# A change to a kernel

A Trainium2 kernel in raw Bass. Each change is traced through the code before it is run; then its result is given, and at the end why.

## The inputs

From the reference program:

~~~python
D_MODEL = 1024
BATCH = 1
SEQ = 256
DEPTH = 2
GRID_W = 64
CTX_LEN = 256
N_MIXERS = 2
HEAD_DIM = 64
NORM_EPS = 1e-6
ATTN_SCALE = HEAD_DIM ** -0.5
A_HEADS = 16
A_KV_HEADS = 4
A_GROUP = A_HEADS // A_KV_HEADS
A_WIDTH = A_HEADS * HEAD_DIM
A_KV_WIDTH = A_KV_HEADS * HEAD_DIM
A_IN = 2 * A_WIDTH + 2 * A_KV_WIDTH
ROPE_THETA = 10000.0
ROPE_AXIS_DIM = HEAD_DIM // 2
ROPE_HALF = ROPE_AXIS_DIM // 2
Q_BLOCK = 128
B_HEADS = 16
B_WIDTH = B_HEADS * HEAD_DIM
B_IN = 4 * B_WIDTH
WIN_R = 8
WIN_C = 16
N_A_LAYERS = (DEPTH + N_MIXERS - 1) // N_MIXERS
N_B_LAYERS = DEPTH // N_MIXERS
N_HEADS = 16
HEAD_DIM_2 = D_MODEL // N_HEADS
MOBA_BLOCK = 256
MOBA_TOPK = 3
N_BUCKETS = 32
MAX_DISTANCE = 128
D_FF = 2816
N_EXPERTS = 8
TOP_K = 2
D_FF_EXPERT = 3584
N_DENSE = (DEPTH + 1) // 2
N_MOE = DEPTH // 2
RMS_EPS = 1e-6
NEG_BIG = -1e30
_drawn_inputs = setup_inputs
def setup_inputs(seed=0):
    out = dict(first_inputs(seed))
    for name, value in second_inputs(seed + 1).items():
        if name != "x":
            out[name + "_2"] = value
    return out
def setup_inputs(seed=0):
    import zlib
    import numpy as np
    out = dict(_drawn_inputs(seed))
    spreads = {}
    factors = {'norm_g': 8.0,
     'a_q_norm_g': 4.456,
     'a_k_norm_g': 8.0,
     'b_rpb': 34.095,
     'final_norm_2': 7.937}
    for name, (base, spread) in spreads.items():
        noise = np.random.default_rng([zlib.crc32(name.encode()), seed]).standard_normal(out[name].shape)
        drawn = base * np.exp(spread * noise) if base else spread * noise
        out[name] = __import__('jax').numpy.asarray(drawn.astype(out[name].dtype))
    for name, factor in factors.items():
        out[name] = (out[name] * factor).astype(out[name].dtype)
    return out
~~~

## The kernel

This version passes the check below. Parts that the changes do not touch are left out, as marked.

~~~python
from contextlib import ExitStack
import numpy as np
import concourse.bass as bass
from concourse import mybir
ALU = mybir.AluOpType
ACT = mybir.ActivationFunctionType
AX = mybir.AxisListType
F32 = mybir.dt.float32
F32R = mybir.dt.float32r
I32 = mybir.dt.int32
U32 = mybir.dt.uint32
P = 128
D = 1024
CH = D // P
# ... lines 15 to 19 left out
GRID_W = 64
# ... lines 21 to 33 left out
TILE = 32
# ... lines 35 to 52 left out
def shape_constants():
# ... lines 54 to 62 left out
    c0 = np.clip(col - 8, 0, GRID_W - 16)[:, None]
# ... lines 64 to 85 left out
def build(nc, A, out):
# ... lines 87 to 93 left out
    units, at, unit_at = [], {}, {}
    def one_unit(name, w, cb, half):
        at.setdefault(name, len(units))
        unit_at[name, cb, half] = len(units)
# ... lines 98 to 130 left out
        for half in range(2):
# ... lines 132 to 162 left out
    def splits_before(n):
        return sum(m < n for m in whole_units)
    def beyond(m, n):
        return whole_units[min(splits_before(m + 1) + n, len(whole_units)) - 1] + 1
# ... lines 167 to 204 left out
    last_unit = {k: unit_at[k, len(v) - 1, 1] for k, v in blocks_of.items()}
# ... lines 206 to 208 left out
    OUT_PAIRS = {6: ([(0, 0), (0, 1)], [(1, 0), (1, 1)], [(2, 0), (2, 1)]), 7: ([(3, 0), (3, 1)], [(4, 0)], []),
                 8: ([(5, 0)], [], []), 9: ([(4, 1), (5, 1), (6, 0), (6, 1)], [], []), 10: ([(7, 0), (7, 1)], [], [])}
    def fill(st, j, part=None):
# ... lines 212 to 220 left out
    def pairs_at(j, part=None):
        parts = OUT_PAIRS.get(j, ([], [], []))
        return parts[part] if part is not None else parts[0] + parts[1] + parts[2]
    def step_unit(name, pos, half):
        return unit_at[name, BLOCK_ORDER[name][pos] if name in BLOCK_ORDER else pos, half]
# ... lines 226 to 245 left out
    def emptied_by(g):
        return group_engine[g], group_engine[:g + 1].count(group_engine[g])
    top = ExitStack()
    with top:
        semaphores = {}
        def sem(name):
            if name not in semaphores:
                semaphores[name] = top.enter_context(nc.semaphore(name))
            return semaphores[name]
        def sb(name, shape, dt=F32, ctx=top):
            return ctx.enter_context(nc.sbuf_tensor(name, shape, dt))
        bank = [top.enter_context(nc.psum_tensor(f"bank{i}", [P, 512], F32)) for i in range(8)]
# ... lines 258 to 285 left out
        h_hi = sb("h_hi", [P, CH, 2 * TOK], F32R, ahead)
        h_lo = sb("h_lo", [P, CH, 2 * TOK], F32R, ahead)
# ... lines 288 to 401 left out
        def hidden_chunks(p, j):
            q0, n = hidden_rows[CH * p + j]
# ... lines 404 to 413 left out
        def result_bank(t, last=False):
# ... lines 415 to 442 left out
        hi_ready, lo_ready, w_used = sem("w_hi_ready"), sem("w_lo_ready"), sem("w_used")
# ... lines 444 to 446 left out
        emptied = {"act": sem("bank_emptied_act"), "dve": sem("bank_emptied_dve")}
# ... lines 448 to 472 left out
        def query_operand(st, h, q0):
            par = h % 2 * HD
            return {"a": q_a, "b": q_b}.get(st, q_2)[par:par + HD, h // 2, q0:q0 + P]
        def key_operand(st, h, k0, n):
            par = h % 2 * HD
            if st == "a":
                return k_a[par:par + HD, h // 4, k0:k0 + n]
            return (k_b if st == "b" else k_2)[par:par + HD, h // 2, k0:k0 + n]
# ... lines 481 to 484 left out
        norm_tiles = {"n0": 4, "n1": 4, "f1": 2, "n2": 2, "n3": 2, "n4": 2, "n5": 2, "n6": 2}
# ... lines 486 to 500 left out
        stage_sem = {role: sem(role) for role in signals}
        def reached(st, role, n):
            stages = list(signals[role])
            return stage_sem[role], sum(signals[role][s] for s in stages[:stages.index(st)]) + n
        S_BANK = {"a": [4, 5, 6, 3], "b": [4, 5], "s": [4, 5], "m": [4, 5]}
# ... lines 506 to 560 left out
        def _(sp):
            def load_unit(n):
                ap, a = units[n]
                if n >= NRAW + NFIRST:
                    m = raw_unit_before(n)
                    if m in whole_units:
                        sp.wait_ge(lo_ready, splits_before(m + 1))
# ... lines 568 to 584 left out
            def load_t5_bias():
                sp.wait_ge(sem("t5_rows_stored"), 16)
                for h in range(HEADS):
                    for t, c0, n, dst in t5_bias(h):
# ... lines 589 to 602 left out
            for n in range(NS):
                if n == 2:
                    for tokens, src in ((slice(0, TT), A["x"]), (slice(TT, 2 * TT), A["ctx"])):
                        sp.dma_start(xs[:, tokens, :], src[0].rearrange("(t p) d -> p t d", p=P)).then_inc(sem("x_landed"), 16)
                if n == step_unit("b_in", 5, 0):
                    sp.wait_ge(*reached("n1", "transposed", CH))
# ... lines 609 to 617 left out
                if n == at["o1"]:
                    wait_used(sp, last_unit["ff"])
# ... lines 620 to 628 left out
            for m in range(7, 10):
                sp.wait_ge(lo_ready, splits_before(NS - 9 + m))
# ... lines 631 to 649 left out
        def _(act):
# ... lines 651 to 670 left out
            def split(upto):
                while state["split"] < min(upto, NS):
                    m = state["split"]
                    state["split"] += 1
                    if m not in whole_units:
                        continue
                    act.wait_ge(*raw_landed(m))
                    if splits_before(m) >= NSPLIT:
                        wait_used(act, whole_units[splits_before(m) - NSPLIT])
                    nc.scalar.activation(w_hi[:, split_slot(m), :], raw_unit(m), ACT.Copy).then_inc(hi_ready, 1)
# ... lines 681 to 688 left out
            nc.scalar.activation(prob[0:HEADS, 0, 0:TOK], bank[7][0:HEADS, 0:TOK], ACT.Copy).then_inc(sem("t5_copied"), 1)
            act.wait_ge(sem("t5_copied"), 1)
            act.wait_ge(sem("cleared"), 5)
            act.dma_start(scratch, prob[0:HEADS, 0, 0:T5W]).then_inc(sem("t5_rows_stored"), 16)
            def keep_mod_row(q):
                l, blocks = MODS[q]
                wait_used(act, unit_at[f"mod{l}", blocks[1], 1])
# ... lines 696 to 707 left out
            def norm(st, tiles, x_done, read_before, midway=None):
                if x_done:
                    norm_squares(st, tiles, x_done)
                if read_before is not None:
# ... lines 712 to 718 stand in the diff
                        act.wait_ge(sem("gain_ready"), 2 * l + c // 4 + 1)
                        if c >= 2:
                            act.wait_ge(*reached(st, "h_lo", c - 1))
                        for w in range(tiles // TT):
                            cols = slice(w * TOK, (w + 1) * TOK)
                            last = nc.scalar.activation(work[:, c % 2, cols], bank[4 + c % 4][:, cols], ACT.Identity,
                                                        bias=mod[:, l, c, w:w + 1], scale=gain[:, l, c, w:w + 1])
                        last.then_inc(sem("h_full_odd"), 1)
                        act.wait_ge(sem("h_full_odd"), CH // 2 * l + c // 2 + 1)
                    else:
                        act.wait_ge(*reached(st, "h_full", c // 2 + 1 if l is not None else c + 1))
                    nc.scalar.activation(h_hi[:, c, 0:tiles * P], work[:, c % 2, 0:tiles * P], ACT.Copy).then_inc(stage_sem["h_hi"], 1)
            def late_norm(st, read_before):
# ... lines 732 to 735 left out
                for c in range(CH):
                    act.wait_ge(*reached(st, "transposed", c + 1))
                    nc.scalar.activation(h_hi[:, c, 0:TOK], late_turned(c), ACT.Copy, scale=late_gain(st, c)).then_inc(stage_sem["h_hi"], 1)
# ... lines 739 to 744 left out
            def evacuate(name, pos, i, evac):
# ... lines 746 to 748 left out
                evac(cb, i, bank[g % 4]).then_inc(emptied["act"], 1)
            def linear(name, blocks, evac, after=None):
                for pos in range(blocks):
                    split(beyond(step_unit(name, pos, 1), 2))
# ... lines 753 to 756 left out
            def attention_by_two(st):
                plan = plans[st]
                ends, n = group_ends(st), len(plan)
                for j in range(n // 2 + 6):
                    for i in (2 * j, 2 * j + 1):
                        if i >= n:
                            continue
                        s = bank[S_BANK[st][i % 4]]
# ... lines 765 to 767 left out
                        for g, (t, q0, k0, nk, c0) in enumerate(plan[i][1]):
                            last = nc.scalar.activation(prob_slot(i)[:, c0:c0 + nk], s[:, c0:c0 + nk], ACT.Exp,
# ... lines 770 to 783 left out
            def attention_b(evac):
                plan = plans["b"]
                for j in range(B_ROUNDS + 3):
# ... lines 787 to 789 left out
                    for u, i in ((2 * j - 2, 2 * j), (2 * j - 1, 2 * j + 1)):
                        if 0 <= u < len(plan):
# ... lines 792 to 795 left out
                        if i < len(plan):
# ... lines 797 to 799 left out
                            nc.scalar.activation(prob_slot(i), bank[S_BANK["b"][i % 2]][:], ACT.Exp, bias=negmax[:, i % 4, 0:1],
# ... lines 801 to 806 left out
            def attention_filled(st, evac):
                if st == "s":
                    nc.scalar.preload_act_table_set("natural_log_exp_and_others")
                def evacuate_part(j, part):
                    for name, pos, half, i in fill(st, j, part):
                        if half and QKV_ORDER[pos] >= 4:
                            evacuate(name, pos, i, evac)
                for j in range(PAIRS + 3):
                    units_now = (2 * j, 2 * j + 1) if j < PAIRS else ()
                    evacuate_part(j - 1, 2)
                    if st == "s":
                        for i in units_now:
                            act.wait_ge(*reached("s", "scores", i + 1))
                            nc.scalar.activation(softplus_slot(i), bank[S_BANK["s"][i % 2]][:, 0:T5W], ACT.Abs).then_inc(sem("s_abs"), 1)
# ... lines 821 to 826 left out
                    else:
                        for i in units_now:
# ... lines 829 to 831 left out
                            for g, (t, q0, k0, nk, c0) in enumerate(plans["m"][i][1]):
                                last = nc.scalar.activation(prob_slot(i)[:, c0:c0 + nk], bank[S_BANK["m"][i % 2]][:, c0:c0 + nk], ACT.Exp,
# ... lines 834 to 849 left out
                            act.wait_ge(sem("s_log_weight"), i + 1)
                            nc.scalar.activation(weight_slot(i), weight_slot(i), ACT.Exp).then_inc(stage_sem["prob"], 1)
                    split(units_by(st, j))
            norm_squares("n0", 4, lambda t: (sem("x_landed"), 32))
# ... lines 854 to 861 stand in the diff
                if cb < 3:
                    j = 4 * cb + i
                    if j >= 3:
                        act.wait_ge(sem("a_qk_normed"), j - 2)
# ... lines 866 to 873 left out
            def turn_a(cb):
                mods("a_in", cb)
                if 1 <= cb <= 3:
                    for tt in range(4):
# ... lines 878 to 880 left out
                        cols = slice(tt * P, (tt + 1) * P)
# ... lines 882 to 884 left out
                            last = nc.scalar.activation(k_a[:, :, cols], src, ACT.Copy)
                        last.then_inc(sem("a_qk_kept"), 1)
            linear("a_in", 5, evac_a, turn_a)
            attention_by_two("a")
# ... lines 889 to 895 stand in the diff
            def evac_b(cb, i, b):
                c = cb % 2 * 4 + i
                if cb < 2:
                    return nc.scalar.activation(q_b[:, c, :].rearrange("p (t n) -> p t n", t=TT), flipped(b),
# ... lines 900 to 917 left out
            def linear_qk(name):
                for pos in range(2):
                    split(beyond(step_unit(name, pos, 1), 2))
# ... lines 921 to 926 left out
            g0 = group_at["ff"]
            for j in range(HF):
                split(ff_at[1, j] + 3)
                act.wait_ge(emptied["dve"], emptied_by(g0 + 2 * j)[1])
# ... lines 931 to 1012 left out
        def _(dve):
# ... lines 1014 to 1019 left out
            def split(upto):
                while state["split"] < min(upto, NS):
                    m = state["split"]
                    state["split"] += 1
                    if m not in whole_units:
                        continue
                    dve.wait_ge(hi_ready, splits_before(m + 1))
                    nc.vector.tensor_tensor(w_lo[:, split_slot(m), :], raw_unit(m),
                                            w_hi[:, split_slot(m), :].bitcast(F32), ALU.subtract).then_inc(lo_ready, 1)
                while state["split"] < NS and state["split"] not in whole_units:
                    state["split"] += 1
# ... lines 1031 to 1058 left out
            def add_mod_bias(q):
# ... lines 1060 to 1066 left out
                last.then_inc(sem("mod_ready"), 1)
            def gains(l, half):
                n = 2 * l + half + 1
                dve.wait_ge(sem("mod_ready"), n)
                c = slice(4 * half, 4 * half + 4)
# ... lines 1072 to 1087 left out
            def late_norm(st):
                for c in range(CH):
                    dve.wait_ge(*reached(st, "h_hi", c + 1))
                    nc.vector.scalar_tensor_tensor(h_lo[:, c, 0:TOK], late_turned(c), late_gain(st, c), h_hi[:, c, 0:TOK].bitcast(F32),
                                                   ALU.mult, ALU.subtract).then_inc(stage_sem["h_lo"], 1)
# ... lines 1093 to 1099 left out
            def evacuate_qk(name, pos, i, flip):
# ... lines 1101 to 1110 left out
                ins.then_inc(emptied["dve"], 1)
            def norm(st, tiles, scale, shift, read_before, midway=None, early=None):
                if st != "n0":
                    norm_diag(st, tiles)
                if st == "n1":
                    split(beyond(last_unit["a_out"], 2))
# ... lines 1117 to 1120 left out
                def rest(c):
                    dve.wait_ge(*reached(st, "h_hi", c + 1))
                    if not (shared and c % 2):
                        dve.wait_ge(*reached(st, "h_full", c // 2 + 1 if shared else c + 1))
                    nc.vector.tensor_tensor(h_lo[:, c, 0:width], work[:, c % 2, 0:width],
                                            h_hi[:, c, 0:width].bitcast(F32), ALU.subtract).then_inc(stage_sem["h_lo"], 1)
                for c in range(CH):
                    if shared and c % 2:
# ... lines 1129 to 1135 stand in the diff
                        dve.wait_ge(*reached(st, "h_lo", c - 1))
                    for w in range(tiles // TT):
                        cols = slice(w * TOK, (w + 1) * TOK)
                        if shift:
                            last = nc.vector.tensor_scalar(work[:, c % 2, cols], bank[4 + c % 4][:, cols], scale(c, w),
                                                           shift(c, w), ALU.mult, ALU.add)
                        else:
                            last = nc.vector.tensor_scalar(work[:, c % 2, cols], bank[4 + c % 4][:, cols], scale(c, w),
                                                           None, ALU.mult)
# ... lines 1145 to 1152 stand in the diff
                    dve.wait_ge(sem("gate_spread"), n + 1)
                    if n < 4:
                        dve.wait_ge(sem("gate_bias_landed"), 32)
                    else:
# ... lines 1157 to 1159 left out
            def attention_by_two(st, gate, read_before):
                plan = plans[st]
                ends, n = group_ends(st), len(plan)
                wait_used(dve, read_before)
                for j in range(n // 2 + 7):
                    for i in (2 * j, 2 * j + 1):
                        if i >= n:
                            continue
                        h, segs, _ = plan[i]
                        s = bank[S_BANK[st][i % 4]]
                        dve.wait_ge(*reached(st, "scores", i + 1))
                        if i >= 4:
                            dve.wait_ge(*reached(st, "exp", i - 3))
                        nc.vector.tensor_reduce(negmax[:, i % 4, 0:len(segs)], s[:].rearrange("p (g n) -> p g n", g=len(segs)), AX.X, ALU.max,
                                                negate=True).then_inc(stage_sem["negmax"], 1)
                    if 0 < j <= n // 2:
                        u = 2 * (j - 1)
                        segs = plan[u][1]
                        two = slice(u % 4, u % 4 + 2)
                        dve.wait_ge(*reached(st, "exp", u + 2))
                        then(nc.vector.reciprocal(inv[:, two, 0:len(segs)], total[:, two, 0:len(segs)]), "dve_step")
                        for i in (u, u + 1):
                            for g, (t, q0, k0, nk, c0) in enumerate(segs):
                                pr = prob_slot(i)[:, c0:c0 + nk]
# ... lines 1184 to 1200 left out
            def attention_b(gate):
                plan = plans["b"]
                for j in range(B_ROUNDS + 3):
                    if j < B_ROUNDS:
                        for i in (2 * j, 2 * j + 1):
                            h, segs, _ = plan[i]
                            s = bank[S_BANK["b"][i % 2]]
                            dve.wait_ge(*reached("b", "scores", i + 1))
                            dve.wait_ge(sem("b_bias_ready"), h + 1)
                            nc.vector.tensor_tensor(s[:, 0:TOK], s[:, 0:TOK], near_bias(h)[:, segs[0][0], :], ALU.add)\
# ... lines 1211 to 1216 left out
                        two = slice(u % 4, u % 4 + 2)
# ... lines 1218 to 1234 left out
            def attention_filled(st, gate):
                def evacuate_part(j, part):
                    for name, pos, half, i in fill(st, j, part):
                        if half and QKV_ORDER[pos] < 4:
                            evacuate_qk(name, pos, i, st == "m")
                for j in range(PAIRS + 3):
# ... lines 1241 to 1249 left out
                    if st == "s":
                        for i in units_now:
                            a, s = softplus_slot(i), bank[S_BANK["s"][i % 2]]
# ... lines 1253 to 1262 left out
                        for i in units_now:
                            o, s = weight_slot(i), bank[S_BANK["s"][i % 2]]
                            dve.wait_ge(sem("s_softplus"), i + 1)
                            nc.vector.tensor_tensor(o, s[:, 0:T5W], o, ALU.subtract).then_inc(sem("s_log_weight"), 1)
                    else:
                        for i in units_now:
                            h, segs, _ = plans["m"][i]
                            s = bank[S_BANK["m"][i % 2]]
                            dve.wait_ge(sem("t5_bias_landed"), 32 * HEADS)
                            dve.wait_ge(*reached("m", "scores", i + 1))
                            for t, c0, nk, b in t5_bias(h):
                                ins = nc.vector.tensor_tensor(s[:, c0:c0 + nk], s[:, c0:c0 + nk], b, ALU.add)
                            ins.then_inc(sem("m_bias_used"), 1)
                        for i in units_now:
                            s = bank[S_BANK["m"][i % 2]]
# ... lines 1278 to 1280 left out
                            for g, (t, q0, k0, nk, c0) in enumerate(plans["m"][i][1]):
                                last = nc.vector.tensor_reduce(negmax[:, i % 4, g:g + 1], s[:, c0:c0 + nk], AX.X, ALU.max, negate=True)
# ... lines 1283 to 1294 left out
                    if st == "m" and units_now:
                        u = 2 * j
                        two, segs = slice(u % 4, u % 4 + 2), plans["m"][u][1]
                        dve.wait_ge(*reached("m", "exp", u + 2))
                        then(nc.vector.reciprocal(inv[:, two, 0:len(segs)], total[:, two, 0:len(segs)]), "dve_step")
                        for i in units_now:
                            for g, (t, q0, k0, nk, c0) in enumerate(segs):
                                pr = prob_slot(i)[:, c0:c0 + nk]
# ... lines 1303 to 1307 left out
            def residual(name, st, tiles, gates):
                g0 = group_at[name]
                for cb in range(2):
                    split(at[name] + 4 if name in ("b_out", "o0", "o1") else beyond(unit_at[name, cb, 1], 1 if (name, cb) == ("a_out", 1) else 2))
                    cols = slice(cb * 512, (cb + 1) * 512)
                    for t in range(tiles):
                        g = g0 + cb * tiles + t
                        dve.wait_ge(product, g + 1)
                        x = xs[:, t, cols]
                        if (name, cb, t) == ("a_out", 1, 1):
                            add_mod_bias(4)
                            gains(1, 1)
                        if gates:
                            tmp = work[:, g % 2, :]
                            if g - g0 >= 2:
                                dve.wait_ge(sem(st + "_x_done"), g - g0 - 1)
                            ins = nc.vector.tensor_tensor(tmp, bank[g % 4][:], gate_b[:, gates(t), cols], ALU.mult)
                            ins.then_inc(emptied["dve"], 1)
                            dve.wait_ge(emptied["dve"], emptied_by(g)[1])
                            ins = nc.vector.tensor_tensor(x, x, tmp, ALU.add)
                        else:
                            ins = nc.vector.tensor_tensor(x, x, bank[g % 4][:], ALU.add)
                            ins.then_inc(emptied["dve"], 1)
                            continue
# ... lines 1332 to 1337 stand in the diff
            def second_half():
                split(unit_at["a_in", 0, 1] + 1)
                add_mod_bias(1)
                gains(0, 1)
            norm("n0", 4, lambda c, w: gain[:, 0, c, w:w + 1], lambda c, w: mod[:, 0, c, w:w + 1], None, second_half,
                 lambda: split(unit_at["a_in", 0, 0] + 1))
            for cb in range(5):
                split(beyond(unit_at["a_in", cb, 1], 1))
                ahead_to = beyond(unit_at["a_in", cb, 1], 2)
# ... lines 1347 to 1353 left out
                for tt in range(4):
# ... lines 1355 to 1358 left out
                    dve.wait_ge(emptied["act"], group_at["a_in"] + j + 1)
# ... lines 1360 to 1394 left out
                    split(min(state["split"] + 1, beyond(unit_at["a_in", cb, 1], 3) if tt >= TT else ahead_to))
# ... lines 1396 to 1398 left out
            dve.wait_ge(emptied["act"], group_at["a_out"])
            attention_by_two("a", gate_a, last_unit["a_in"])
# ... lines 1401 to 1403 left out
            residual("a_out", "a", 4, lambda t: t // TT)
            norm("n1", 4, lambda c, w: gain[:, 1, c, w:w + 1], lambda c, w: mod[:, 1, c, w:w + 1], last_unit["a_out"])
            for pos in range(7):
                split(beyond(step_unit("b_in", pos, 1), 2))
# ... lines 1408 to 1412 left out
            dve.wait_ge(emptied["act"], emptied_by(group_at["b_in"] + 27)[1])
# ... lines 1414 to 1448 left out
            g0 = group_at["ff"]
            by_tokens = lambda ap: ap.rearrange("p (a n) -> p a n", a=2)
            root_twice = root_row.unsqueeze(1).broadcast_to([P, 2, TOK])
            for j in range(HF):
# ... lines 1453 to 1455 left out
                dve.wait_ge(product, g0 + 2 * j + 1)
                if j >= 2:
                    dve.wait_ge(sem("ff_hid"), j - 1)
                nc.vector.tensor_tensor(by_tokens(hid_s[:, j % 2, :]), by_tokens(bank[(g0 + 2 * j) % 4][:]), root_twice, ALU.mult)\
                  .then_inc(emptied["dve"], 1)
                split(ff_at[3, j] + 3)
                dve.wait_ge(product, g0 + 2 * j + 2)
# ... lines 1463 to 1465 left out
                nc.vector.tensor_tensor(by_tokens(hid_f[:, j % 2, :]), by_tokens(bank[(g0 + 2 * j + 1) % 4][:]), root_twice, ALU.mult)\
                  .then_inc(emptied["dve"], 1)
                dve.wait_ge(emptied["dve"], emptied_by(g0 + 2 * j + 1)[1])
# ... lines 1469 to 1478 left out
            for half in range(2):
                for t in range(TT):
                    if (t, half) == (1, 1):
                        wait_used(dve, last_unit["ff"])
# ... lines 1483 to 1598 left out
            def visit(v, groups, last):
# ... lines 1600 to 1614 left out
                for t in range(TT):
                    dst = pick_g[:, t, 0:groups * P].rearrange("p (a b s) -> p a b s", a=groups, b=4)
                    src = slot_number[:, 0:groups * TILE].rearrange("p (a s) -> p a s", a=groups).unsqueeze(2)
                    ins = nc.vector.tensor_scalar(dst, src.broadcast_to([P, groups, 4, TILE]), now[:, t:t + 1], now[:, 4 + t:5 + t],
# ... lines 1619 to 1658 left out
        def _(pool):
# ... lines 1660 to 1665 left out
            root("n0", 4)
# ... lines 1667 to 1677 left out
            root("n1", 4)
# ... lines 1679 to 1713 left out
            def visit(v, groups):
                rows = groups * TILE
# ... lines 1716 to 1727 left out
        def _(pe):
# ... lines 1729 to 1738 left out
            def mod_unit(q, s, half):
                l, blocks = MODS[q]
                m = unit_at[f"mod{l}", blocks[s], half]
# ... lines 1742 to 1755 left out
            def turn_mod(q):
                pe.wait_ge(sem("mod_row_ready"), q + 1)
                for i in range(4):
                    ins = nc.tensor.matmul(mod_bank(q)[:, 4 * i:4 * i + 4], mod_row[:, i * P:(i + 1) * P], spread, start=True, stop=True)
                ins.then_inc(sem("mod_turned"), 1)
            pe.wait_ge(sem("silu_c_ready"), 2)
            pe.wait_ge(sem("cleared"), 2)
            pe.wait_ge(sem("spread_landed"), 16)
            mod_units(0, 0, 1)
            turn_mod(0)
# ... lines 1766 to 1773 stand in the diff
                        last = nc.tensor.matmul(bank[4 + c % 4][:, t * P:(t + 1) * P], xs[:, t, c * P:(c + 1) * P], diag[:, t, :],
                                                start=True, stop=True)
                    last.then_inc(stage_sem["transposed"], 1)
            def late_norm(st):
                for c in range(CH):
                    if c == 0 or c == (2 if st == "n4" else 4):
                        pe.wait_ge(*late_x(st, min(c, 1)))
                    if c >= 4:
                        pe.wait_ge(*reached(st, "h_lo", c - 3))
# ... lines 1783 to 1785 left out
            def spread_root(st):
                pe.wait_ge(*reached(st, "diag", TT))
                pe.wait_ge(*reached(st, "h_lo", CH))
# ... lines 1789 to 1798 left out
            def half_group(name, pos, half, i, form, first=None, by_chunk=None):
                m = step_unit(name, pos, half)
                if i == 0:
                    pe.wait_ge(lo_ready, splits_before(m + 1))
# ... lines 1803 to 1806 left out
                if half == 0 and g >= 4:
                    pe.wait_ge(emptied[emptied_by(g - 4)[0]], emptied_by(g - 4)[1])
                b = bank[g % 4]
                for c in range(4):
                    k = 4 * half + c
                    if by_chunk:
                        pe.wait_ge(*reached(by_chunk, "h_lo", k + 1))
                    first_, last_ = half == 0 and c == 0, half == 1 and c == 3
                    if form[0] == "rows":
                        cols = slice(form[1] * P, (form[1] + 1) * P)
                        ins = three(b[:], h_hi[:, k, cols], h_lo[:, k, cols], hi[:, c, :], lo[:, c, :], first_, last_)
                    else:
                        cols = slice(form[1] * P, (form[1] + 1) * P)
                        ins = three(b[:, 0:form[2]], hi[:, c, cols], lo[:, c, cols], h_hi[:, k, 0:form[2]], h_lo[:, k, 0:form[2]],
                                    first_, last_)
                if half:
# ... lines 1823 to 1829 stand in the diff
                def one(part, i):
                    h = h_lo if part == 2 else h_hi
                    w = lo if part == 1 else hi
                    own = slice(i * P, (i + 1) * P)
                    start, stop = (half, c, part) == (0, 0, 0), (half, c, part) == (1, 3, 2)
                    if name == "a_in":
                        return nc.tensor.matmul(bank[i][:], h[:, k, own], w[:, c, :], start=start, stop=stop)
                    return nc.tensor.matmul(bank[i][:, 0:TOK], w[:, c, own], h[:, k, 0:TOK], start=start, stop=stop)
                if half:
                    pe.wait_ge(lo_ready, splits_before(m + 1))
                    pe.wait_ge(*reached(st, "h_lo", k + 1))
                    for i in range(4):
                        for part in range(3):
                            ins = one(part, i)
# ... lines 1844 to 1861 stand in the diff
                for cb in range(begin, blocks):
                    for half in range(2):
                        for i, f in enumerate(forms(cb)):
                            half_group(name, cb, half, i, f, reached(st, "h_lo", CH) if st and cb == 0 and half else None)
# ... lines 1866 to 1874 left out
            def out_pair(st, p, cb):
                name = filled[st][1]
                g0, half = group_at[name], p // 4
                if p + cb == 0:
                    for g in (g0 - 1, group_at[filled[st][0]] + sum(blocks_of[filled[st][0]][:5]) - 1):
                        pe.wait_ge(emptied[emptied_by(g)[0]], emptied_by(g)[1])
                m = unit_at[name, cb, half]
                if p % 4 == 0:
                    pe.wait_ge(lo_ready, splits_before(m + 1))
                pe.wait_ge(*reached(st, "out_lo", p + 1))
                hi, lo = unit_view(w_hi, m, 4), unit_view(w_lo, m, 4)
                for t in range(TT):
                    tok = slice(t * P, (t + 1) * P)
                    ins = three(bank[(g0 + cb * TT + t) % 4][:], attended(0, st, p)[:, tok], attended(1, st, p)[:, tok], hi[:, p % 4, :], lo[:, p % 4, :],
                                p == 0, p == PAIRS - 1)
                    if p == PAIRS - 1:
# ... lines 1891 to 1896 stand in the diff
                for j in range(n // 2 + 4):
                    if j < n // 2:
# ... lines 1899 to 1911 stand in the diff
                        pe.wait_ge(*reached(st, "prob", u + 1))
                        if u >= 2:
                            pe.wait_ge(*reached(st, "prob_t", u - 1))
                        for k in range(4):
# ... lines 1916 to 1918 left out
                    if 0 <= v < n:
                        p = plan[v][2]
# ... lines 1921 to 1924 left out
                        pieces = [(t, k0 // P + k, c0 + k * P, k == 0, k == nk // P - 1)
                                  for t, q0, k0, nk, c0 in plan[v][1] for k in range(nk // P)]
                        for t, chunk, c, first, end in pieces:
                            for u in (v, v + 1):
                                par = u % 2 * HD
                                last = nc.tensor.matmul(b[par:par + HD, t * P:(t + 1) * P], value_operand(st, plan[u][0], chunk),
# ... lines 1931 to 1934 left out
            def attention_b():
                plan = plans["b"]
                values = group_at["b_in"] + sum(blocks_of["b_in"][:7])
                pe.wait_ge(emptied["act"], emptied_by(values - 1)[1])
# ... lines 1939 to 1944 left out
                        last = nc.tensor.transpose(bank[T_BANK["b"][0]][:, k * P:(k + 1) * P], prob_slot(u)[:, k * P:(k + 1) * P], eye)
                    last.then_inc(stage_sem["prob_turned"], 1)
                for j in range(B_ROUNDS + 3):
# ... lines 1948 to 1957 stand in the diff
                    if 0 <= v < len(plan):
                        p = plan[v][2]
                        if v % 4 == 0 and p:
                            pe.wait_ge(*reached("b", "gated", p))
                        if p == PAIRS // 2:
                            pe.wait_ge(emptied["act"], emptied_by(values + 3)[1])
                        pe.wait_ge(*reached("b", "prob_t", v + 2))
                        b = bank[O_BANK["b"][0]]
                        t, q0, k0, nk, c0 = plan[v][1][0]
                        for chunk in range(4):
                            for u in (v, v + 1):
                                par = u % 2 * HD
                                last = nc.tensor.matmul(b[par:par + HD, t * P:(t + 1) * P], value_operand("b", plan[u][0], k0 // P + chunk),
# ... lines 1971 to 1979 left out
            def attention_filled(st):
                name = filled[st][0]
                g0 = group_at[name]
                def evacuated(blocks):
                    who, n = emptied_by(g0 + sum(blocks_of[name][:blocks]) - 1)
                    return emptied[who], n
                def pieces(j, part):
                    for piece in fill(st, j, part):
                        half_group(*piece, qkv_form(piece[1], piece[3]))
                    for p, cb in pairs_at(j, part):
# ... lines 1990 to 1998 left out
                def weighted_sums(p):
# ... lines 2000 to 2005 left out
                    chunks = [(t, k0 // P + c, c0 + c * P, c == 0, c == nk // P - 1)
                              for t, q0, k0, nk, c0 in plans[st][2 * p][1] for c in range(nk // P)]
                    for n, (t, chunk, c0, first, end) in enumerate(chunks):
                        for u in (2 * p, 2 * p + 1):
                            par = u % 2 * HD
                            last = nc.tensor.matmul(b[par:par + HD, t * P:(t + 1) * P], value_operand(st, u, chunk),
                                                    prob_t_slot(u)[:, c0:c0 + P], start=first, stop=end)
                            if n + 1 == len(chunks):
                                last.then_inc(stage_sem["mixed"], 1)
                for j in range(PAIRS + 3):
                    if j in (0, PAIRS // 2):
                        pe.wait_ge(*evacuated(2 if j == 0 else 5))
                    if j < PAIRS:
                        if j:
# ... lines 2020 to 2030 stand in the diff
                                nc.tensor.matmul(last_keys, future[:, 0:P], future[:, P:2 * P].unsqueeze(1).broadcast_to([P, 2, P]),
                                                 start=False, stop=True).then_inc(stage_sem["scores"], 1)
                    if 0 <= j - 2 < PAIRS:
# ... lines 2034 to 2041 left out
            def spread_gates(w, n0):
                pe.wait_ge(sem("gate_sel_ready"), 1)
                for half in range(2):
                    nc.tensor.matmul(bank[4 + (n0 + half) % 4][:], gate_sel[:, 2 * half + w, :], gate_row[:],
                                     start=True, stop=True).then_inc(sem("gate_spread"), 1)
# ... lines 2047 to 2067 stand in the diff
                turn_qk(cb)
                if cb == 3:
                    turn_mod(3)
            def turn_qk(cb):
# ... lines 2072 to 2082 left out
            linear("a_in", 5, lambda cb: rows(4) if cb < 3 else cols(2 * TOK), turn_a, begin=1)
            pe.wait_ge(sem("a_qk_kept"), 12)
            pe.wait_ge(sem("mod_ready"), 3)
            pe.wait_ge(emptied["act"], group_at["a_out"])
# ... lines 2087 to 2089 left out
            def mods_in_a_out(cb, half, i):
                if cb == 1 and (half, i) == (0, 3):
                    mod_units(*mods_between["a_out", 1])
                if cb == 1 and (half, i) == (1, 0):
                    turn_mod(4)
            linear("a_out", 2, lambda cb: rows(4), lambda cb: mods_done("a_out", cb), between=mods_in_a_out)
            pe.wait_ge(sem("gate_ready"), 4)
# ... lines 2097 to 2104 stand in the diff
                mods_done("b_in", pos)
                if pos == 3:
                    pe.wait_ge(sem("mod_row_ready"), 6)
                    spread_gates(0, 4)
# ... lines 2109 to 2117 left out
            g0 = group_at["ff"]
            def ff_out(j):
                m = ff_at[2, j]
                pe.wait_ge(lo_ready, splits_before(m + 1))
                pe.wait_ge(sem("ff_hid_lo"), j + 1)
                hi, lo = unit_view(w_hi, m, 2), unit_view(w_lo, m, 2)
                for half in range(2):
                    for t in range(TT):
                        for c in range(2):
                            tok = slice(c * TOK + t * P, c * TOK + (t + 1) * P)
                            n = slice(half * 512, (half + 1) * 512)
# ... lines 2129 to 2133 left out
            for j in range(HF):
                for kind in (1, 3):
                    m = ff_at[kind, j]
                    g = g0 + 2 * j + (kind == 3)
                    pe.wait_ge(lo_ready, splits_before(m + 1))
                    who, n = emptied_by(g - 4)
                    pe.wait_ge(emptied[who], n)
                    hi, lo = unit_view(w_hi, m, 8), unit_view(w_lo, m, 8)
                    for i in range(2):
                        for c in range(CH):
                            if g == g0 and i == 0:
                                pe.wait_ge(*reached("n3", "h_lo", c + 1))
                            f = slice(i * P, (i + 1) * P)
                            ins = three(bank[g % 4][:, i * TOK:(i + 1) * TOK], hi[:, c, f], lo[:, c, f], h_hi[:, c, 0:TOK], h_lo[:, c, 0:TOK],
                                        c == 0, c == CH - 1)
                    ins.then_inc(product, 1)
                    if g == g0:
# ... lines 2151 to 2158 left out
            for half in range(2):
                who, n = emptied_by(group_at["o1"] + TT * (half + 1) - 1)
                pe.wait_ge(emptied[who], n)
                for t in range(TT):
                    for c in range(4):
                        cols = slice((4 * half + c) * P, (4 * half + c + 1) * P)
# ... lines 2165 to 2192 left out
            def visit(v, groups, last):
# ... lines 2194 to 2220 left out
                def combine(before):
                    pe.wait_ge(sem("y_ready"), v)
                    for tok in range(TT):
                        for t in range(before):
                            for b in range(4):
                                part = slice(b * TILE, (b + 1) * TILE)
                                ins = nc.tensor.matmul(bank[COMBINE_BANKS[b]][:, tok * TOK:(tok + 1) * TOK],
                                                       pick_gt[part, t, tok * P:(tok + 1) * P], y_row[part, t, :],
# ... lines 2229 to 2278 left out
                for tok in range(TT):
                    for t in range(groups):
                        if tok == 0 and t:
                            pe.wait_ge(sem("last_y_ready_dve"), t)
                        for b in range(4):
                            part = slice(b * TILE, (b + 1) * TILE)
# ... lines 2285 to 2310 left out
~~~

## The check

Each version is built for the chip and then run in the instruction-level simulator with its race detector on. The run must end, and the outputs must be finite and agree with the reference within bounds. A version can fail by a data race, a semaphore race, a deadlock, NaN or inf, wrong values, a read of memory that it has not written, or a refusal by the build. The simulator fills memory that was never written with NaN and refuses most reads of bytes that still belong to an earlier tile. The race detector takes semaphore waits and drains, with what follows from them, as order. Queue order serves between TensorE's matmuls and transposes, except in the row-tile case below; on another engine it does not order a compute instruction's write after an earlier compute instruction's read, whatever the distance. It also counts as data races, when nothing orders them, two engines on one PSUM bank and 32-partition quadrant, reads included; two matmuls from different row tiles of one tiling mode into one bank and quadrant; and two Pool instructions in which different Q7 cores both read or both write the same 16 partitions, the cores being counted from each operand's start partition. A wait on an engine's compute instruction covers its earlier compute instructions. Most reads of SBUF or PSUM bytes last written under another tensor's name are refused, padding included.

## Change 1, to the kernel above

~~~diff
--- before.py
+++ after.py
@@ -712,7 +712,7 @@
                     wait_used(act, read_before)
                 l = {"n0": 0, "n1": 1}.get(st)
                 for c in range(CH):
-                    if midway and c == CH // 2:
+                    if midway and c == CH // 2 - 1:
                         midway()
                     if l is not None and c % 2:
                         act.wait_ge(*reached(st, "transposed", c + 1))
@@ -854,8 +854,9 @@
             keep_mod_row(0)
             split(unit_at["a_in", 0, 0] + 1)
             def second_half():
+                split(unit_at["a_in", 0, 1] + 1)
                 keep_mod_row(1)
-                split(unit_at["a_in", 0, 1] + 1)
+                split(beyond(unit_at["a_in", 0, 1], 1))
             norm("n0", 4, None, None, second_half)
             act.wait_ge(sem("t5_rows_stored"), 16)
             def evac_a(cb, i, b):
@@ -889,7 +890,7 @@
             split(beyond(last_unit["a_out"], 1))
             keep_mod_row(4)
             norm_squares("n1", 4, lambda t: (sem("a_x_done"), 5 + t))
-            split(beyond(last_unit["a_out"], 2))
+            split(beyond(last_unit["a_out"], 3))
             norm("n1", 4, None, last_unit["a_out"])
             def flipped(b):
                 return b[:, 0:TOK].rearrange("p (t n) -> p t n", t=TT)[:, :, ::-1]
@@ -1129,7 +1130,6 @@
                         rest(c - 1)
                         continue
                     if midway and c == CH // 2:
-                        rest(c - 1)
                         midway()
                     dve.wait_ge(*reached(st, "transposed", c + 1))
                     if c >= 2:
@@ -1145,8 +1145,10 @@
                     last.then_inc(stage_sem["h_full"], 1)
                     if early and c == 0:
                         early()
-                    if c and not (midway and c == CH // 2):
+                    if c:
                         rest(c - 1)
+                    if c == CH // 2:
+                        split(beyond(unit_at["a_in", 0, 1], 1) if st == "n0" else beyond(last_unit["a_out"], 3))
                 rest(CH - 1)
             def add_gates(n0, n1):
                 for n in range(n0, n1):
@@ -1332,6 +1334,8 @@
                         ins.then_inc(sem(st + "_x_done"), 1)
             nc.vector.tensor_tensor(mix_gain[:], vec_t[:, V_MIX:V_MIX + CH], vec_t[:, V_FINAL:V_FINAL + CH], ALU.mult)\
               .then_inc(sem("mix_gain_ready"), 1)
+            dve.wait_ge(sem("t5_copied"), 1)
+            nc.vector.memset(bank[7][:], 0.0).then_inc(sem("bank_7_cleared"), 1)
             norm_diag("n0", 4)
             add_mod_bias(0)
             gains(0, 0)
@@ -1766,8 +1770,10 @@
             pe.wait_ge(sem("t5_copied"), 1)
             def norm_chunks(st, tiles, chunks):
                 for c in chunks:
-                    if c >= 4:
-                        pe.wait_ge(*reached(st, "h_lo", c - 3))
+                    if c >= 4 and c % 2:
+                        pe.wait_ge(sem("h_full_odd"), CH // 2 * (st == "n1") + c // 2 - 1)
+                    elif c >= 4:
+                        pe.wait_ge(*reached(st, "h_full", c // 2 - 1))
                     if (st, c) == ("n1", 3):
                         pe.wait_ge(sem("mod_ready"), 4)
                     for t in range(tiles):
@@ -1823,7 +1829,7 @@
                     ins.then_inc(product, 1)
                 elif i == blocks_of[name][pos] - 1:
                     ins.then_inc(w_used, 1)
-            def first_products(name, st, half, c):
+            def first_products(name, st, half, c, parts=(0, 1, 2)):
                 m, k = step_unit(name, 0, half), 4 * half + c
                 hi, lo = unit_view(w_hi, m, 4), unit_view(w_lo, m, 4)
                 g0 = group_at[name]
@@ -1844,18 +1850,18 @@
                         if c == 3:
                             ins.then_inc(product, 1)
                     return
-                pe.wait_ge(hi_ready, splits_before(m + 1))
-                pe.wait_ge(*reached(st, "h_hi", k + 1))
-                for i in range(4):
-                    if c == 0 and g0:
-                        pe.wait_ge(emptied[emptied_by(g0 + i - 4)[0]], emptied_by(g0 + i - 4)[1])
-                    one(0, i)
-                pe.wait_ge(lo_ready, splits_before(m + 1))
-                for i in range(4):
-                    one(1, i)
-                pe.wait_ge(*reached(st, "h_lo", k + 1))
-                for i in range(4):
-                    ins = one(2, i)
+                for part in parts:
+                    if part == 0:
+                        pe.wait_ge(hi_ready, splits_before(m + 1))
+                        pe.wait_ge(*reached(st, "h_hi", k + 1))
+                    if part == 1:
+                        pe.wait_ge(lo_ready, splits_before(m + 1))
+                    if part == 2:
+                        pe.wait_ge(*reached(st, "h_lo", k + 1))
+                    for i in range(4):
+                        if c + part == 0 and g0:
+                            pe.wait_ge(emptied[emptied_by(g0 + i - 4)[0]], emptied_by(g0 + i - 4)[1])
+                        ins = one(part, i)
                 if c == 3:
                     ins.then_inc(w_used, 1)
             def linear(name, blocks, forms, after=None, st=None, between=None, begin=0):
@@ -1891,6 +1897,10 @@
                         ins.then_inc(product, 1)
                 if (p, cb) == (3, 1):
                     ins.then_inc(w_used, 1)
+            def score(b, c0, nk, st, h, q0, k0, quarter, start, stop):
+                part = slice(quarter * TILE, (quarter + 1) * TILE)
+                return nc.tensor.matmul(bank[b][part, c0:c0 + nk], query_operand(st, h, q0)[:, part], key_operand(st, h, k0, nk),
+                                        start=start, stop=stop)
             def attention_by_two(st):
                 plan = plans[st]
                 starts, n = group_starts(st), len(plan)
@@ -1899,13 +1909,13 @@
                         if j >= 2:
                             pe.wait_ge(*reached(st, "exp", 2 * j - 2))
                         for g in range(len(plan[2 * j][1])):
-                            for i in (2 * j, 2 * j + 1):
-                                h, segs, _ = plan[i]
-                                t, q0, k0, nk, c0 = segs[g]
-                                last = nc.tensor.matmul(bank[S_BANK[st][i % 4]][:, c0:c0 + nk], query_operand(st, h, q0),
-                                                        key_operand(st, h, k0, nk), start=True, stop=True)
-                                if g + 1 == len(segs):
-                                    last.then_inc(stage_sem["scores"], 1)
+                            for quarter in range(4):
+                                for i in (2 * j, 2 * j + 1):
+                                    h, segs, _ = plan[i]
+                                    t, q0, k0, nk, c0 = segs[g]
+                                    last = score(S_BANK[st][i % 4], c0, nk, st, h, q0, k0, quarter, True, True)
+                                    if g + 1 == len(segs) and quarter == 3:
+                                        last.then_inc(stage_sem["scores"], 1)
                     for u in (2 * j - 4, 2 * j - 3):
                         if not 0 <= u < n:
                             continue
@@ -1948,10 +1958,12 @@
                     if j < B_ROUNDS:
                         if j:
                             pe.wait_ge(*reached("b", "exp", 2 * j))
-                        for i in (2 * j, 2 * j + 1):
-                            h, ((t, q0, k0, nk, c0),), _ = plan[i]
-                            nc.tensor.matmul(bank[S_BANK["b"][i % 2]][:], query_operand("b", h, q0), key_operand("b", h, k0, nk),
-                                             start=True, stop=True).then_inc(stage_sem["scores"], 1)
+                        for quarter in range(4):
+                            for i in (2 * j, 2 * j + 1):
+                                h, ((t, q0, k0, nk, c0),), _ = plan[i]
+                                last = score(S_BANK["b"][i % 2], 0, 512, "b", h, q0, k0, quarter, True, True)
+                                if quarter == 3:
+                                    last.then_inc(stage_sem["scores"], 1)
                     if 0 < j <= B_ROUNDS:
                         turn(2 * j - 2)
                     v = 2 * j - 4
@@ -2020,11 +2032,11 @@
                             pe.wait_ge(*((sem("s_log_weight"), 2 * j) if st == "s" else reached("m", "exp", 2 * j)))
                         segs = plans[st][2 * j][1]
                         for g, (t, q0, k0, nk, c0) in enumerate(segs):
-                            for i in (2 * j, 2 * j + 1):
-                                last = nc.tensor.matmul(bank[S_BANK[st][i % 2]][:, c0:c0 + nk], query_operand(st, i, q0),
-                                                        key_operand(st, i, k0, nk), start=g == 0 or st == "m", stop=st == "m")
-                                if st == "m" and g + 1 == len(segs):
-                                    last.then_inc(stage_sem["scores"], 1)
+                            for quarter in range(4):
+                                for i in (2 * j, 2 * j + 1):
+                                    last = score(S_BANK[st][i % 2], c0, nk, st, i, q0, k0, quarter, g == 0 or st == "m", st == "m")
+                                    if st == "m" and g + 1 == len(segs) and quarter == 3:
+                                        last.then_inc(stage_sem["scores"], 1)
                         if st == "s":
                             for i in (2 * j, 2 * j + 1):
                                 last_keys = bank[S_BANK[st][i % 2]][:].rearrange("p (a n) -> p a n", a=2)[:, :, 0:P]
@@ -2047,21 +2059,20 @@
             rows = lambda n: [("rows", t) for t in range(n)]
             cols = lambda n: [("cols", i, n) for i in range(4)]
             pe.wait_ge(*reached("n0", "diag", 4))
-            norm_chunks("n0", 4, range(4))
+            norm_chunks("n0", 4, range(3))
             first_products("a_in", "n0", 0, 0)
-            norm_chunks("n0", 4, [4])
-            first_products("a_in", "n0", 0, 1)
-            pe.wait_ge(*reached("n0", "h_lo", 4))
+            pe.wait_ge(sem("bank_7_cleared"), 1)
             mod_units(*mods_between["a_in", 0])
+            first_products("a_in", "n0", 0, 1, (0, 1))
+            turn_mod(1)
+            first_products("a_in", "n0", 0, 1, (2,))
+            pe.wait_ge(sem("mod_ready"), 2)
+            norm_chunks("n0", 4, [3, 4])
+            first_products("a_in", "n0", 0, 2)
             norm_chunks("n0", 4, [5])
-            first_products("a_in", "n0", 0, 2)
-            turn_mod(1)
-            norm_chunks("n0", 4, [6])
             first_products("a_in", "n0", 0, 3)
-            first_products("a_in", "n0", 1, 0)
-            pe.wait_ge(sem("mod_ready"), 2)
-            norm_chunks("n0", 4, [7])
-            for c in range(1, 4):
+            norm_chunks("n0", 4, [6, 7])
+            for c in range(4):
                 first_products("a_in", "n0", 1, c)
             def turn_a(cb):
                 mods_done("a_in", cb)
@@ -2097,8 +2108,8 @@
             pe.wait_ge(*reached("n1", "diag", 4))
             norm_chunks("n1", 4, range(4))
             for c in range(4):
+                norm_chunks("n1", 4, [c + 4])
                 first_products("b_in", "n1", 0, c)
-                norm_chunks("n1", 4, [c + 4])
             for c in range(4):
                 first_products("b_in", "n1", 1, c)
             def after_b_in(pos):
~~~

### Trace

1. The hunks, in order.
- ACT `norm`: `midway` moves from c=4 to c=3.
- ACT `second_half`: splits `a_in` 0,1, keeps mod row 1, then splits one more whole unit.
- ACT before n1: splits 3 ahead, was 2.
- DVE `norm`: `rest(c - 1)` no longer precedes `midway()`; it always follows the chunk. A split is added after chunk 4.
- DVE: memset of `bank[7]`, semaphore `bank_7_cleared`.
- PE `norm_chunks`: the wait on `h_lo` becomes `h_full_odd` or `h_full`.
- PE `first_products`: gets `parts`.
- PE `score`: four 32-column matmuls in place of one of 128, in stages a, b, s, m.
- PE n0 and n1 sequences reordered.

2. Is the `norm_chunks` wait enough to reuse banks 4 to 7? In n0 and n1, DVE reads even chunks' banks and signals `h_full`; ACT reads odd ones and signals `h_full_odd`. `rest` and the `h_hi` copy read `work`, not these banks.
- c=4 (bank 4): `h_full` 1, chunk 0.
- c=5: odd 5//2-1 = 1, chunk 1.
- c=6: `h_full` 2, chunk 2.
- c=7: odd 2, chunk 3.
- n1 adds 4, and ACT's count is `CH // 2 * l + c // 2 + 1`, so c=5 waits for 5, chunk 1 of n1.

All match. A stage with l None would count `h_full` per chunk, and c=6 would then be too weak. The printed calls of `norm_chunks` are only n0 and n1; any others are left out.

3. `work` reuse without the early `rest(3)`. DVE chunk 4 writes `work[:, 0]` after `h_lo` 3; `rest(2)` had waited for `h_hi` 3, so both readers of chunk 2 are done. ACT chunk 5 writes `work[:, 1]` after `reached(st, "h_lo", c - 1)` = 4, which `rest(3)` gives after chunk 4. Ordered.

4. Does n0 run to its end?
- PE issues chunks 0 to 2.
- DVE c=0 gives `h_full` 1; ACT gives `h_hi` 1; DVE `rest(0)` gives `h_lo` 1; PE does product 0.
- ACT chunk 1 gives `h_hi` 2. DVE c=2 needs transposed 3 and `h_lo` 1, gives `h_full` 2, and `rest(1)` gives `h_lo` 2. ACT c=2 gives `h_hi` 3.
- ACT c=3 enters `midway`: it splits, then waits for the mod units of q=1. PE needs product 0 and `bank_7_cleared` first, both available.
- PE parts 0 and 1 of c=1 need `h_hi` 2; `turn_mod(1)` needs `mod_row_ready` 2, from ACT.
- DVE c=3 runs `rest(2)` (`h_hi` 3), then c=4 `midway`: split, `add_mod_bias(1)`, `gains(0, 1)`. The old `rest(3)` here would need `h_hi` 4, which needs transposed 4, which now waits for `mod_ready` 2. Its removal breaks that cycle.
- PE takes `h_lo` 2, `mod_ready` 2, chunks 3 and 4.
- ACT gives `h_hi` 4. DVE chunk 4 then gives `h_full` 3, `h_lo` 4.
- Product 2 needs 3 and 3, chunk 5 needs odd 1, product 3 needs 4 and 4, chunks 6 and 7 need `h_full` 2 and odd 2, and the last products follow `rest` up to `h_lo` 8.

No cycle stands in these lines.

5. Can the extra ACT split in `second_half` block? `beyond(unit_at["a_in", 0, 1], 1)` reaches whole unit index 2. ACT waits for use of index 2-NSPLIT if NSPLIT is at most 2, and unit 0 is used only at product 3, behind this ACT point: a hang. In n1, L+3 needs NSPLIT of at least 3 likewise. NSPLIT's line is left out. `linear` keeps two units of a block in use and splits two beyond, which suits four slots but also works with fewer. The landing of the raw unit depends on NRAW and the stream order, also left out. This stays a risk, not a finding. On the DVE side the new split waits for `hi_ready` 3, which ACT gave before `h_hi` 4, and `rest(3)` had already waited for that.

6. Is `bank[7]` free for the memset? ACT reads the t5 rows from `bank[7]` and signals `t5_copied`; DVE waits on it. Could `turn_mod(0)` or its row use bank 7? PE's `turn_mod(0)` needs `mod_row_ready` 1, from `keep_mod_row(0)`, after the t5 copy in ACT's program. So the t5 matmul comes before `mod_units(0, 0, 1)`, and no printed `t5_copied` wait separates the two. The old chunk 3 also wrote bank 7 with no `mod_ready` wait. Both point to q=0 being elsewhere. The lines of `mod_bank` are left out.

7. Is bank 7 the q=1 bank? The old code put `h_lo` 4 before `mod_units` and `mod_ready` 2 before chunk 7 only; that fits bank 7 alone. Formerly chunk 3 had filled all its partitions; now the memset does, so a copy of unwritten rows does not meet NaN. PE waits for `bank_7_cleared`, so memset and matmul do not collide. Chunk 3 follows `mod_ready` 2, after DVE's read, and ACT's read precedes `mod_row_ready` 2. A float32 VectorE write to PSUM is legal.

8. `first_products` with `parts`. The start condition (0,0,0) occurs once per bank; the emptied wait is at c + part = 0. Splitting c=1 leaves groups open in banks 0 to 3 while `turn_mod(1)` clears bits in bank 7 only. `w_used` still rises after c=3, after the mod units, as before.

9. `score`. The stationary operand is [64, 32], the output rows 32q to 32q+31, q=3 starting at 96; the Trainium skill on TensorE allows starts 0/32/64/96 and ties the column tile to the output's partition. Every quarter covers its own rows, all 128 in total. With start at g=0 (stage s), `first_mm` clears bank × written quadrant only, so quarter 1 does not disturb quarter 0; g=1 finds clear bits at its columns and overwrites; the `future` matmul with start False adds on set bits, on all four quadrants.

10. Row tiles in one bank? Heads 2j and 2j+1 start at partitions 0 and 64 and write banks 4 and 5 (for a: 4, 5, 6, 3, where even i gets even heads if the plan pairs them, which `par = u % 2 * HD` supports). Each bank × quadrant therefore meets one row tile. The `future` matmul is full height, another tiling mode, as before.

11. Counts of `scores`: one increment per i, at quarter 3 of the last segment in stages a, b and m, and on the `future` matmul in stage s. Matmuls complete in issue order, so it covers all quarters. In stage b the counts are 2 per round. The dtype of q and k is left out.

12. n1: chunk c+4 now precedes product c. Chunk 4 needs `h_full` 1 only, chunk 7 needs odd 6, and neither needs a product. ACT reaches its split 3 ahead after `norm_squares`, so `norm_diag` on DVE and its split 2 ahead can go on and free raw slots. No loop here.

13. Weighing. No printed line gives a fault. The riskiest new access is the q=1 use of bank 7 before chunk 3, closed by `bank_7_cleared` before and `mod_ready` 2 after. What remains is a hang if the hidden slot counts are too small for the deeper splits. The forecast is a pass.

Verdict before the run: it passes the check (chance of passing: 76 in 100).

### Result

The version passed the check. It also gave the right result on a Trainium2 chip.

## Why change 1 passed

A near version read memory that it had not written, or went out of bounds:

~~~text
RuntimeError: Attempt to read data for psum tensor bank7 (id: 8) accessed memory that's partially uninitialized
~~~

From that version to this one:

~~~diff
--- before.py
+++ after.py
@@ -1335,4 +1335,6 @@
             nc.vector.tensor_tensor(mix_gain[:], vec_t[:, V_MIX:V_MIX + CH], vec_t[:, V_FINAL:V_FINAL + CH], ALU.mult)\
               .then_inc(sem("mix_gain_ready"), 1)
+            dve.wait_ge(sem("t5_copied"), 1)
+            nc.vector.memset(bank[7][:], 0.0).then_inc(sem("bank_7_cleared"), 1)
             norm_diag("n0", 4)
             add_mod_bias(0)
@@ -2060,4 +2062,5 @@
             norm_chunks("n0", 4, range(3))
             first_products("a_in", "n0", 0, 0)
+            pe.wait_ge(sem("bank_7_cleared"), 1)
             mod_units(*mods_between["a_in", 0])
             first_products("a_in", "n0", 0, 1, (0, 1))
~~~

The easiest place to break was bank 7. `norm_chunks` writes chunk `c` to `bank[4 + c % 4]`, so chunk 3 fills bank 7. Before the change, chunks 0 to 3 all came before `mod_units(*mods_between["a_in", 0])`. After it, `range(3)` stops at bank 6, and chunk 3 follows `mod_ready` 2. Apart from the new memset, no printed line then fills the bank before the q=1 modulation work. The near version was refused with `psum tensor bank7` and "partially uninitialized".

The two versions differ only in the memset of `bank[7][:]`, in DVE's wait on `t5_copied` before it and in PE's wait on `bank_7_cleared`. The deciding rule comes from the check and its message: for most reads, every byte that the instruction reads must have been written. The message names no instruction. The reader is likely the copy of the modulation row or the bias step after `turn_mod(1)`, which would cover more than the matmuls wrote; `mod_bank` and both bodies are left out.

The memset waits for `t5_copied`, so it does not overtake ACT's read of the T5 rows, and PE waits for the memset, so the two engines do not meet in the bank. Chunk 3 comes later, after `mod_ready` 2. The Trainium skill on PSUM permits a VectorE write of a 4-byte dtype and says that such a write leaves `has_written` unchanged. The chip run was right as well.

The trace in hindsight. The forecast was right. Step 7 decided it: chunk 3 used to fill bank 7, the memset now does, and `bank_7_cleared` and `mod_ready` 2 order its neighbours. Steps 6 and 7 inferred the q=1 bank from waits, since `mod_bank` is left out; the message's `bank7` supports that inference. Step 5's doubt about NSPLIT and NRAW rested on left-out lines, and the pass shows that the deeper splits do not hang. Step 4's removal of `rest(3)` before `midway()` recounts correctly: it would need `h_hi` 4, hence transposed 4, hence `mod_ready` 2 from that same `midway()`.

To carry over. When a matmul that filled a whole PSUM bank moves behind other work in that bank, check whether that work reads bytes that only the moved write had covered. A fill put in its place must be ordered after the bank's earlier reader and before its next writer, as the two waits do here.
